# A change to a kernel

A Trainium2 kernel in raw Bass. Each change is traced through the code before it is run; then its result is given, and at the end why.

## The inputs

From the reference program:

~~~python
D_MODEL = 1024
BATCH = 1
SEQ = 256
DEPTH = 1
CHUNK = 64
CONV_DIM = D_MODEL
CONV_WIDTH = 31
GLA_HEADS = 4
GLA_DK = D_MODEL // 2
GLA_DV = D_MODEL
GLA_HK = GLA_DK // GLA_HEADS
GLA_HV = GLA_DV // GLA_HEADS
GATE_RANK = 16
GATE_TAU = 16.0
N_GROUPS = 8
EXPERTS_PER_GROUP = 8
N_EXPERTS = N_GROUPS * EXPERTS_PER_GROUP
TOP_K = 2
D_EXPERT = D_MODEL // 2
MOE_BLOCK = 128
LN_EPS = 1e-5
RMS_EPS = 1e-6
DEEPNORM_ALPHA = (2.0 * DEPTH) ** 0.25
DEEPNORM_BETA = (8.0 * DEPTH) ** -0.25
IN_SPLITS = (CONV_DIM, CONV_DIM, GLA_DK, GLA_DK, GLA_DV, GLA_DV, GATE_RANK, D_MODEL, D_MODEL)
D_IN_PROJ = sum(IN_SPLITS)
PLE_DIM = 256
EPS = 1e-6
LRU_WIDTH = 1024
LRU_BLOCKS = 8
LRU_BLOCK = LRU_WIDTH // LRU_BLOCKS
LRU_CONV = 4
LRU_C = 8.0
N_HEADS = 8
HEAD_DIM = 128
N_KV_HEADS = 2
GROUP = N_HEADS // N_KV_HEADS
ATTN_WIDTH = N_HEADS * HEAD_DIM
KV_WIDTH = N_KV_HEADS * HEAD_DIM
IDX_HEADS = 8
IDX_DIM = 64
TOPK_MAX = 256
Q_BLOCK = 128
N_BUCKETS = 32
MAX_DISTANCE = 128
D_FF = 3072
def setup_inputs(seed=0):
    out = dict(first_inputs(seed))
    for name, value in second_inputs(seed + 1).items():
        if name != "x":
            out[name + "_2"] = value
    return out
def setup_inputs(seed=0):
    import zlib
    import numpy as np
    out = dict(_drawn_inputs(seed))
    spreads = {}
    factors = {'b_in': 3.885,
     'conv_b': 3.681,
     'conv_ln_g': 2.86,
     'conv_ln_b': 5.34,
     'b_conv_out': 4.132,
     'b_gate_up': 3.554,
     'gla_norm_g': 3.708,
     'b_router_group': 6.873,
     'b_router_expert': 7.423,
     'lru_conv_b_2': 4.165,
     'lru_ba_2': 64.0,
     'lru_bx_2': 43.147,
     'q_norm_2': 8.0,
     'k_norm_2': 8.0,
     'ffn_conv_b_2': 8.0,
     'ple_norm_2': 7.568}
    for name, (base, spread) in spreads.items():
        noise = np.random.default_rng([zlib.crc32(name.encode()), seed]).standard_normal(out[name].shape)
        drawn = base * np.exp(spread * noise) if base else spread * noise
        out[name] = __import__('jax').numpy.asarray(drawn.astype(out[name].dtype))
    for name, factor in factors.items():
        out[name] = (out[name] * factor).astype(out[name].dtype)
    return out
~~~

## The kernel

This version passes the check below. Parts that the changes do not touch are left out, as marked.

~~~python
from contextlib import ExitStack
import numpy as np
import concourse.bass as bass
from concourse import mybir
ALU = mybir.AluOpType
ACT = mybir.ActivationFunctionType
F32 = mybir.dt.float32
F32R = mybir.dt.float32r
I32 = mybir.dt.int32
U32 = mybir.dt.uint32
AX_X = mybir.AxisListType.X
P = 128
T = 256
TT = T // P
D = 1024
DC = D // P
UNIT = 4096
# ... lines 18 to 27 left out
RANK = 16
TAU = 16.0
NG, EPG = 8, 8
NE = NG * EPG
# ... lines 32 to 36 left out
PACK = 4
GROUPS = NE // PACK
STEPS = 3
LOW_PIECES = 4
ALL_STEPS = GROUPS * STEPS
NH, NKV, HD = 8, 2, 128
QPK = NH // NKV
IH, ID = 8, 64
TOPK = 64
NB, MAXD = 32, 128
# ... lines 47 to 108 left out
BANK = _bank_table()
# ... lines 110 to 121 left out
def build(nc, a, out):
    with ExitStack() as ctx:
# ... lines 124 to 126 left out
        def S(name):
            if name not in sems:
                sems[name] = ctx.enter_context(nc.semaphore(name))
            return sems[name]
        banks = [ctx.enter_context(nc.psum_tensor(f"bank{i}", [P, 512], F32)) for i in range(8)]
        shapes = {"ring": [P, RING, UNIT], "slab": [P, 11, 2048], "rows": [P, 3, D]}
# ... lines 133 to 135 left out
        ring, slab, rows = (sb(name, shape) for name, shape in shapes.items())
        cols = sb("cols", [P, NCOLS])
        w_flr = sb("w_flr", [P, DC, STRIP])
        w_route = sb("w_route", [P, DC, NG + NE])
        b_route = sb("b_route", [P, NG + NE])
# ... lines 141 to 143 left out
        before = sb("before", [P, P])
        slots = sb("slots", [P, P])
        slots_i = sb("slots_i", [P, P], I32)
        numbers = sb("numbers", [P, NE])
        numbers_i = sb("numbers_i", [P, NE], I32)
# ... lines 149 to 151 left out
        meta_store = sb("meta", [P, GROUPS, 4 * PACK])
# ... lines 153 to 156 left out
        over = sb("over", [P, 1], I32)
        bias_dram = nc.dram_tensor("bias_scratch", (NH, 512), F32, kind="Internal").ap()
# ... lines 159 to 166 left out
        spare = [slab[:, 9:11, :], slab[:, 4:7:2, :]]
        apart = slab[:, 5:8:2, :]
        beside = (slab[:, 8, 0:D], slab[:, 8, D:2 * D], slab[:, 3, D:2 * D], rows[:, 0, :])
        xg = slab[:, 1, 0:1024].rearrange("p (c s) -> p c s", c=DC)
        silu_sb = slab[:, 1, 1024:1536]
        hid_t = slab[:, 1, 1536:2048].rearrange("p (m s) -> p m s", m=4)
        y_sb = slab[:, 2, 0:1024]
        hid = slab[:, 2, 1024:1536]
        spread = slab[:, 2, 1536:1792]
        sel = slab[:, 3, 0:256].rearrange("p (t j s) -> p t j s", t=TT, j=PACK)
        selw = slab[:, 3, 256:512].rearrange("p (t j s) -> p t j s", t=TT, j=PACK)
        ln2_pieces = slab[0:8, 2, 1792:2048]
        meta = meta_store[:].rearrange("p g (a j) -> p g a j", a=4)
        meta_f = slab[:, 3, 512:528].rearrange("p (a j) -> p a j", a=4)
        logit = slab[:, 2, 0:TT * 72].rearrange("p (t n) -> p t n", t=TT)
        mask = slab[:, 2, 256:256 + TT * NE].rearrange("p (t n) -> p t n", t=TT)
        mask_a = slab[:, 2, 384:384 + TT * NE].rearrange("p (t n) -> p t n", t=TT)
        mask_b = slab[:, 2, 512:512 + TT * NE].rearrange("p (t n) -> p t n", t=TT)
        picked = slab[:, 2, 640:640 + TT * 64].rearrange("p (t i g) -> p t i g", t=TT, i=EPG)
        e_log = slab[:, 2, 768:768 + TT * 8].rearrange("p (t n) -> p t n", t=TT)
        onehot = slab[:, 2, 784:784 + TT * 8].rearrange("p (t n) -> p t n", t=TT)
        e_exp = slab[:, 2, 800:800 + TT * 8].rearrange("p (t n) -> p t n", t=TT)
        kT = slab[:, 7, 0:512].rearrange("p (h t) -> p h t", h=NKV)
        v2 = slab[:, 7, 512:1024].rearrange("p (t n) -> p t n", t=TT)
        qiT = slab[:, 7, 1024:2048].rearrange("p (c t) -> p c t", c=4)
        kiT = slab[:, 8, 0:256]
        wi_rows = slab[0:IH, 9, 0:T]
        score = slab[:, 8, 256:768].rearrange("p (t s) -> p t s", t=TT)
        work = slab[:, 8, 768:1280].rearrange("p (t s) -> p t s", t=TT)
        k_sq = slab[:, 8, 1280:1792]
        wih = slab[:, 8, 1792:1808].rearrange("p (t h) -> p t h", t=TT)
        best = slab[:, 8, 1808:1816]
        q_scale = small[:, 0:TT * NH]
        qk_gain = small[:, 144:145]
        rel = [slab[:, s, :] for s in (6, 9)]
        lgt = slab[:, 4, :].rearrange("p (h s) -> p h s", h=NH)
        prob_t = slab[:, 5, :].rearrange("p (s h t) -> p s h t", s=TT, h=NH)
        hT = slab[:, 1:4, :].rearrange("p a (c t) -> p (a c) t", c=DC)
        turn_ = [banks[BANK[name][0]] for name in TASKS1[-8:]]
        acc = [turn_[0:2], turn_[2:4]]
        gate_bank, up_bank, low_bank, high_bank = turn_[4:8]
        pair_banks = (low_bank, high_bank, up_bank, acc[0][0])
        def states(n, h):
            s, at = ((10, 1024), (4, 0), (4, 1024), (7, 1024))[n]
            return slab[:, s, at + HV * h:at + HV * h + HV]
        kiwi = slab[:, 8, 512:512 + DC * 136]
        kiwi_parts = [slab[:, s, 512:512 + DC * 136].rearrange("p (c n) -> p c n", c=DC)[:, :, ID:136] for s in (7, 8)]
        rel_rows = slab[0:NB, 5, 1024:1024 + NH]
        buckets = slab[0:NB, 5, 1040:1040 + 511]
        rel_table = slab[0:NH, 5, 0:511]
        slotted = slab[:, 2, 896:1024]
        def indexer_head(j, m):
            return 4 * (j // 2) + j % 2 + 2 * m
        def square_sum(stage, t, h):
            return small[:, 80 + 8 * stage + 2 * t + h:81 + 8 * stage + 2 * t + h]
        def sum_count(stage, t, h):
            return 4 * stage + (2 * h + t if stage == 2 else 2 * t + h) + 1
        def rms_factor(stage, t):
            return small[:, 84 + 8 * stage + t:85 + 8 * stage + t]
        def rms_shift(stage, t):
            return small[:, 86 + 8 * stage + t:87 + 8 * stage + t]
        def bank(task):
            return banks[BANK[task][0]]
        def take_bank(task):
            b, use = BANK[task]
            if use:
                nc.tensor.wait_ge(S(f"bank_read{b}"), use)
            return bank(task)
        def full(ins, task):
            ins.then_inc(S(f"bank_full{BANK[task][0]}"), 1)
        def wait_full(eng, task):
            b, use = BANK[task]
            eng.wait_ge(S(f"bank_full{b}"), use + 1)
            return bank(task)
        def read(ins, task):
            ins.then_inc(S(f"bank_read{BANK[task][0]}"), 1)
        def wait_read(eng, *tasks):
            for task in tasks:
# ... lines 245 to 251 stand in the diff
            at = {(0, 1): (4, 5, "s0", "s1"), (0, 2): ("apart", "beside", 0, 1),
                  (1, 0): (2, 3, 4, 5), (1, 1): ("s0", "s1", 0, 1), (1, 2): (4, 5, "apart", "beside")}[group, i][j]
            if at == "beside":
                return beside
            return apart if at == "apart" else spare[int(at[1])] if isinstance(at, str) else ring_pair(at)
        def blocks(place, i):
            n = 512 if i < 2 else D
            if place is beside:
                return beside
# ... lines 261 to 268 stand in the diff
            else:
                wait_full(eng, name)
        def wait_landed(eng, part, name):
            n = UNITS[part].index(name)
            eng.wait_ge(S(f"unit_landed{n % STREAM}"), 16 * (part * (len(UNITS1) // STREAM + 1) + n // STREAM + 1))
        def split_count(part, name):
            return 2 * (part * len(SPLIT[0]) + SPLIT[part].index(name)) + part
        KIWI_COUNT = 2 * len(SPLIT[0])
        vector_halves = [split_count(0, "mix1_1") + 2, split_count(1, "mo1_1") + 2]
        def wait_low(eng, n):
            if n in vector_halves:
                eng.wait_ge(S("low_by_vector"), vector_halves.index(n) + 1)
            else:
                eng.wait_ge(S("low_ready"), n - sum(m < n for m in vector_halves))
        def halves(part, name):
            slot_, high = ring[:, UNITS[part].index(name) % STREAM, :], ring[:, STREAM + SPLIT[part].index(name) % 2, :]
            if by_rows(name):
                return [tuple(x[:, 2048 * h:2048 * h + 2048] for x in (slot_, high)) for h in range(2)]
            return [tuple(x.rearrange("p (c n) -> p c n", c=DC)[:, :, 256 * h:256 * h + 256] for x in (slot_, high))
                    for h in range(2)]
        def r32(ap):
            return bass.AP(parts[ap.tensor.name], ap.offset, ap.ap)
        xt_parts = (chan(8), chan(9))
        conv_parts = (chan(4), chan(3))
        gla_parts = (chan(5), chan(10))
        merged_parts = (chan(8), chan(1))
        xn_parts = (chan(0), rows[:, 0:2, :].rearrange("p a (c t) -> p (a c) t", c=4))
        xn3_parts = (chan(0), chan(9))
        xn3_both = slab[:, 0:10:9, :]
        def right_half(w, j):
            return slab[:, 4, 1024 * w + T * j:1024 * w + T * j + T]
        lru_parts = (chan(5), chan(1))
        att_parts = (chan(9), chan(6))
        merged2_parts = (chan(7), chan(3))
        hid_parts = (hT, slab[:, 6:9, :].rearrange("p a (c t) -> p (a c) t", c=DC))
        block = ctx.enter_context(nc.Block())
        @block.sync
        def _(sp):
            sp.dma_start(slab[:, 0, :], a["xT"]).then_inc(S("xt_landed"), 16)
            for n, name in enumerate(UNITS1):
                if n >= STREAM:
                    wait_used(sp, UNITS1[n - STREAM])
                if name == "yc3":
                    wait_full(sp, "csq_all")
                    sp.dma_start(tok(2), a["x"].rearrange("o (t p) d -> p (o t) d", p=P)).then_inc(S("x_landed"), 16)
                    wait_read(sp, "v0_1", "v1_1")
                    sp.dma_start(rows[:, 0, :], a["ln1_b"].partition_broadcast(P)).then_inc(S("x_landed"), 16)
                if n == 0:
                    for h, name_ in enumerate(("first_half_landed", "unit_landed0")):
                        cut = slice(256 * h, 256 * h + 256)
                        sp.dma_start(ring[:, 0, :].rearrange("p (c n) -> p c n", c=DC)[:, :, cut],
                                     a["units1"][0].rearrange("p (c n) -> p c n", c=DC)[:, :, cut]
                                     ).then_inc(S(name_), 16)
                else:
# ... lines 323 to 355 stand in the diff
            wait_used(sp, "yc1")
            first_quarter(0)
            wait_used(sp, "yc3")
            first_quarter(1)
            wait_read(sp, "yc0", "yc1", "yc2", "yc3")
            early_matrix(0, 1, 3)
            wait_used(sp, "mix0_1")
            first_quarter(2)
            early_matrix(0, 1, 1)
            wait_used(sp, "mix1_1")
            first_quarter(3)
            early_matrix(0, 1, 0)
            sp.wait_ge(S("x1_ready"), 2 * TT)
            early_matrix(0, 2, 1)
            sp.wait_ge(S("quarter_used"), 1)
            early_matrix(0, 2, 2)
            sp.wait_ge(S("quarter_used"), 2)
            early_matrix(0, 2, 3)
            sp.wait_ge(S("quarter_used"), 3)
            early_matrix(1, 0, 0)
            sp.wait_ge(S("step_done"), 1)
            early_matrix(1, 0, 1)
            sp.wait_ge(S("step_done"), 2)
            early_matrix(1, 0, 2)
            early_matrix(1, 0, 3)
            early_matrix(1, 1, 0)
            early_matrix(1, 1, 1)
            sp.wait_ge(S("step_done"), 3)
            early_matrix(1, 1, 2)
            early_matrix(1, 1, 3)
            early_matrix(1, 2, 2)
            early_matrix(1, 2, 3)
            sp.wait_ge(S("step_done"), 4)
            early_matrix(1, 2, 0)
            early_matrix(1, 2, 1)
            with sp.Fori(1, GROUPS // 2 - 1) as q:
                for h in range(2):
                    stream_group(2 * q + h, 2 * q + h, h)
            stream_group(GROUPS - 2, GROUPS - 2, 0)
            stream_group(GROUPS - 1, GROUPS - 1, 1, steps=(0, 1))
            sp.wait_ge(S("step_done"), ALL_STEPS - 2)
            for hf in range(2):
                for m in range(4):
                    last_piece(hf, m)
# ... lines 400 to 409 left out
            for n, _task in enumerate(UNITS2):
# ... lines 411 to 413 left out
                sp.dma_start(ring[:, s, :], a["units2"][n]).then_inc(S(f"unit_landed{s}"), 16)
# ... lines 415 to 421 left out
        def _(pool):
# ... lines 423 to 430 left out
            g.iota(numbers_i[:], pattern=[[1, NE]], base=0, channel_multiplier=0).then_inc(S("consts_begun"), 1)
# ... lines 432 to 477 left out
            pool.wait_ge(S("step_done"), 2 * STEPS)
            pool.dma_start(rel_rows, a["rel_bias"]).then_inc(S("small2_landed"), 16)
            pool.dma_start(buckets, a["buckets"]).then_inc(S("small2_landed"), 16)
# ... lines 481 to 506 left out
        def _(pe):
            mm = nc.tensor.matmul
            units = [0, 0]
            def unit(part=0, cols_=512):
# ... lines 511 to 513 left out
                w = ring[:, s, :].rearrange("p (c n) -> p c n", n=cols_)
# ... lines 515 to 517 left out
                high = ring[:, STREAM + SPLIT[part].index(name) % 2, :].rearrange("p (c n) -> p c n", n=cols_)
                return high, w, split_count(part, name)
            def products(out_, w, x, swap, wcol, xcol, half_, start=True, stop=True,
# ... lines 521 to 524 left out
                if not isinstance(w, tuple):
# ... lines 526 to 598 left out
            def turn_normed(src, pre, stage, t):
                for k in range(2):
                    pe.wait_ge(S("xn_half"), 4 * stage + 2 * t + k + 1)
                    o = take_bank(f"{pre}t{2 * t + k}")
                    for i in range(4):
                        c = 4 * k + i
                        last = nc.tensor.transpose(o[:, P * i:P * i + P], src[:, t, P * c:P * c + P], ident[:])
# ... lines 606 to 614 left out
            w = ring[:, 0, :].rearrange("p (c n) -> p c n", c=DC)
# ... lines 616 to 650 left out
            for t in range(TT):
                for hp in range(2):
                    tasks = [f"kv{4 * t + 2 * i + hp}" for i in range(2)]
                    o = [take_bank(task) for task in tasks]
                    for m in range(2):
                        h = 2 * hp + m
                        at = 1024 + 512 * t + P * h
                        for i, task in enumerate(tasks):
                            b = CHUNK * i
                            last = mm(o[i][:, HV * m:HV * m + HV], slab[b:b + CHUNK, 5, at:at + P],
# ... lines 661 to 713 left out
                        c = 4 * k + i
                        last = nc.tensor.transpose(o[:, P * i:P * i + P], tok(0)[:, t, P * c:P * c + P], ident[:])
                    full(last, f"x1t{2 * t + k}")
                o = take_bank(f"lg{t}")
                for c in range(DC):
                    if c % 4 == 0:
                        wait_read(pe, f"x1t{2 * t + c // 4}")
                    last = mm(o[:, 0:72], chan(1)[:, c, P * t:P * t + P], w_route[:, c, :],
                              start=c == 0, stop=c == DC - 1)
                full(last, f"lg{t}")
            def begin_sums(sums):
                for t, hf in sums:
                    mm(acc[t][hf][:], alphas[:], tok(0)[:, t, 512 * hf:512 * hf + 512], start=True, stop=False)
            wait_read(pe, *TASKS1[-8:-4])
            pe.wait_ge(S("consts_ready"), CONSTS)
            pe.wait_ge(S("x1_ready"), 2 * TT)
            begin_sums([(0, 1), (1, 0), (1, 1)])
            pe.wait_ge(S("mask_ready"), TT)
            o = take_bank("pos")
            mm(o[:, 0:64], before[:], mask[:, 0, :], start=True, stop=True)
            mm(o[:, 64:128], before[:], mask[:, 1, :], start=True, stop=False)
            mm(o[:, 64:128], ones[:], mask[:, 0, :], start=False, stop=True)
            mm(o[:, 128:192], ones[:], mask[:, 0, :], start=True, stop=False)
            full(mm(o[:, 128:192], ones[:], mask[:, 1, :], start=False, stop=True), "pos")
            keep_clock(5, pair_banks[3])
            wait_read(pe, "pos", "lg1")
            def gather_chunk(out_, c):
                for t in range(TT):
                    last = mm(out_, tok(0)[:, t, c::DC], sel[:, t, :, :].rearrange("p j s -> p (j s)"),
                              start=t == 0, stop=t == 1)
                return last
            def gather(number):
                pe.wait_ge(S("sel_ready"), number + 1)
                for c in range(DC):
                    last = gather_chunk((low_bank, high_bank)[c // 4][:, P * (c % 4):P * (c % 4) + P], c)
                last.then_inc(S("xg_full"), 1)
            def gather_pair(k):
                pe.wait_ge(S("sel_ready"), 1)
                for i in range(2):
                    last = gather_chunk(pair_banks[k][:, P * i:P * i + P], 2 * k + i)
                last.then_inc(S("xg_full" if k == 3 else "pair_gathered"), 1)
            def landed(i, step, use, group=None):
# ... lines 756 to 763 stand in the diff
                wt = landed(w, step, use, group)
                for c in range(DC):
                    for j in range(PACK):
                        last = mm(b[CAP * j:CAP * j + CAP, :], xg[:, c, CAP * j:CAP * j + CAP], wt[j][c],
                                  start=c == 0, stop=c == DC - 1, tile_position=(0, CAP * j))
                last.then_inc(S("step_done"), 1)
            def gate_by_quarters():
                for quarter in range(4):
                    if quarter % 2 == 0:
                        gather_pair(quarter)
                        gather_pair(quarter + 1)
                    pe.wait_ge(S(("pair0_copied", "pair1_copied", "xg0_copied", "xg1_copied")[quarter]), 1)
                    pe.wait_ge(S(f"unit_landed{quarter}"), 16 * (len(UNITS1) // STREAM + 1))
                    wt = ring[:, quarter, :].rearrange("p (e c n) -> p e c n", e=PACK, c=2)
                    for i in range(2):
                        c = 2 * quarter + i
                        for j in range(PACK):
                            last = mm(gate_bank[CAP * j:CAP * j + CAP, :], xg[:, c, CAP * j:CAP * j + CAP],
                                      wt[:, j, i, :], start=c == 0, stop=c == DC - 1, tile_position=(0, CAP * j))
                    last.then_inc(S("quarter_used" if quarter < 3 else "step_done"), 1)
            def turn_hidden(number):
                pe.wait_ge(S("hid_ready"), number + 1)
                for m in range(4):
                    last = nc.tensor.transpose(gate_bank[:, P * m:P * m + P], hid[:, m::4], ident[:])
                last.then_inc(S("hid_t_full"), 1)
            def turn_spread(number):
                pe.wait_ge(S("selw_ready"), number + 1)
                for t in range(TT):
                    last = nc.tensor.transpose(up_bank[:, P * t:P * t + P],
                                               selw[:, t, :, :].rearrange("p j s -> p (j s)"), ident[:])
                last.then_inc(S("spread_full"), 1)
            def down(number, step, use, group=None):
                pe.wait_ge(S("hid_t_copied"), number + 1)
                parts_ = landed(2, step, use, group)
                for m in range(4):
                    wt = [parts_[j][m] for j in range(PACK)]
                    for hf, b in enumerate((low_bank, high_bank)):
                        for j in range(PACK):
                            last = mm(b[CAP * j:CAP * j + CAP, :], hid_t[:, m, CAP * j:CAP * j + CAP],
                                      wt[j][:, 512 * hf:512 * hf + 512], start=m == 0, stop=m == 3,
                                      tile_position=(0, CAP * j))
                last.then_inc(S("step_done"), 1)
            def combine(number, again=False):
                pe.wait_ge(S("spread_copied"), number + 1)
                pe.wait_ge(S("y0_copied"), number + 1)
                pe.wait_ge(S("y1_copied"), number + 1)
                for t in range(TT):
                    for hf in range(2):
                        last = mm(acc[t][hf][:], spread[:, P * t:P * t + P], y_sb[:, 512 * hf:512 * hf + 512],
                                  start=False, stop=False, skip_group_check=again)
                last.then_inc(S("combined"), 1)
            def last_down(number, step, use):
# ... lines 816 to 825 stand in the diff
                                      tile_position=(0, CAP * j))
                    last.then_inc(S("step_done" if hf else "quarter_used"), 1)
                    if hf == 0:
                        pe.wait_ge(S("spread_copied"), number + 1)
                        pe.wait_ge(S("y0_copied"), number + 1)
                    else:
                        pe.wait_ge(S("y1_copied"), number + 1)
                    for t in range(TT):
                        last = mm(acc[t][hf][:], spread[:, P * t:P * t + P], y_sb[:, 512 * hf:512 * hf + 512],
                                  start=False, stop=True)
                        if hf == 0 and t == 1:
                            last.then_inc(S("tile_combined"), 1)
                        elif t == 0 and hf:
                            last.then_inc(S("tile_combined"), 1)
                last.then_inc(S("combined"), 1)
            def wait_xg(number):
                pe.wait_ge(S("xg0_copied"), number + 1)
                pe.wait_ge(S("xg1_copied"), number + 1)
            def group(number, h, pair, first=False, final=False):
                begun = number if pair is None else None
                pair = 0 if pair is None else pair
                if first:
                    gate_by_quarters()
                    gate_up(1, 1, 0, begun)
                    begin_sums([(0, 0)])
                else:
                    wait_xg(number)
                    gate_up(0, 3 * h, 3 * pair + 3 * h // 2, begun)
                    pe.wait_ge(S("spread_copied"), number)
                    combine(number - 1)
                    if not final:
                        gather(number + 1)
                    gate_up(1, 3 * h + 1, 3 * pair + (3 * h + 1) // 2, begun)
                turn_hidden(number)
                turn_spread(number)
                if not final and not first:
                    wait_xg(number + 1)
                if final:
                    last_down(number, 3 * h + 2, 3 * pair + (3 * h + 2) // 2)
                else:
                    down(number, 3 * h + 2, 3 * pair + (3 * h + 2) // 2, begun)
                if first:
# ... lines 868 to 870 left out
            def spread_ln2():
                pe.wait_ge(S("ln2_landed"), 32)
                pe.wait_ge(S("spread_copied"), GROUPS - 1)
                for i in range(2):
                    if i:
                        pe.wait_ge(S("ln2_copied"), 2)
                    for k in range(4):
                        at = T * (k % 2)
                        last = mm((gate_bank, up_bank)[k // 2][:, at:at + T],
# ... lines 880 to 884 left out
            group(0, 0, None, first=True)
            group(1, 1, None)
            with pe.Fori(1, GROUPS // 2 - 1) as q:
                for h in range(2):
                    group(2 * q + h, h, q)
            group(GROUPS - 2, 0, GROUPS // 2 - 1)
# ... lines 891 to 893 left out
            group(GROUPS - 1, 1, GROUPS // 2 - 1, final=True)
            keep_clock(6, up_bank)
            with pe.If(more > 0):
                with pe.Fori(1, ROUNDS) as r:
                    with pe.Fori(0, GROUPS // 2) as q:
                        for h in range(2):
                            n = r * GROUPS + 2 * q + h
                            use = 3 * GROUPS // 2 * r + 3 * q
# ... lines 902 to 905 left out
                            gate_up(0, 3 * h, use + 3 * h // 2)
                            gate_up(1, 3 * h + 1, use + (3 * h + 1) // 2)
                            turn_hidden(n)
                            turn_spread(n)
                            down(n, 3 * h + 2, use + (3 * h + 2) // 2)
# ... lines 911 to 916 left out
            full(mm(o[0:NH, 0:511], rel_rows, buckets, start=True, stop=True), "relb")
# ... lines 918 to 1058 left out
        def _(act):
            A = nc.scalar.activation
            def per_chunk(tasks, dst, func, bias=None, scale=1.0, first=0):
                for i, task in enumerate(tasks):
                    o = wait_full(act, task)
                    for m in range(2):
                        c = first + 2 * i + m
                        b = col(bias, c) if bias else 0.0
                        ins = A(dst[:, c, :], o[:, T * m:T * m + T], func, bias=b, scale=scale)
# ... lines 1068 to 1102 left out
            for j in range(2):
                b, use = BANK[f"dec{j}"]
                act.wait_ge(S(f"bank_read{b}"), use)
# ... lines 1106 to 1118 left out
            for h in range(H1):
# ... lines 1120 to 1122 left out
                dst = chan(10)[:, 2 * h:2 * h + 2, :].rearrange("p a t -> p (a t)")
                read(A(dst, o[:, 0:512], ACT.Copy, scale=HK ** -0.5), f"o{h}")
                wait_read(act, f"o{h}")
                A(chan(5)[:, 2 * h:2 * h + 2, :].rearrange("p a t -> p (a t)"), dst, ACT.Square
# ... lines 1127 to 1146 left out
            A(o[:, 0:T], o[:, 0:T], ACT.Sqrt, bias=eps_ln[:], scale=1.0 / (STRIP * D)).then_inc(S("csq_root"), 1)
# ... lines 1148 to 1179 left out
            def take_pair(k, done):
                act.wait_ge(S("pair_gathered"), k + 1)
                A(slab[:, 1, 256 * k:256 * k + 256], pair_banks[k][:, 0:256], ACT.Copy).then_inc(S(done), 1)
            def take_xg(number, beside=True):
                act.wait_ge(S("xg_full"), number + 1)
                if beside:
                    act.wait_ge(S("step_done"), STEPS * number - 1)
                A(slab[:, 1, 0:512], low_bank[:], ACT.Copy).then_inc(S("xg0_copied"), 1)
            def silu_gate(number):
                act.wait_ge(S("step_done"), STEPS * number + 1)
# ... lines 1190 to 1193 left out
            def take_y(number, last=False):
                if last:
                    act.wait_ge(S("quarter_used"), 4)
                else:
                    act.wait_ge(S("step_done"), STEPS * number + STEPS)
# ... lines 1199 to 1224 left out
            with act.If(more > 0):
                with act.Fori(1, ROUNDS) as r:
                    with act.Fori(0, GROUPS) as it:
                        n = r * GROUPS + it
                        take_xg(n, beside=False)
# ... lines 1230 to 1244 left out
            def rms_root(stage, t):
                act.wait_ge(S("rms_sum"), sum_count(stage, t, 1))
                act.wait_ge(S("rms_shift"), 2 * stage + t + 1)
                A(rms_factor(stage, t), square_sum(stage, t, 1), ACT.Sqrt, bias=rms_shift(stage, t), scale=1.0 / D
# ... lines 1249 to 1287 left out
            read(A(rel_table, o[0:NH, 0:511], ACT.Copy), "relb")
            wait_read(act, "relb")
            act.dma_start(bias_dram[:, 0:511], rel_table).then_inc(S("relb_stored"), 16)
            def load_bias(t):
                src = bass.AP(bias_dram.tensor, bias_dram.offset + P * t, [[1, P], [512, NH], [1, T]])
                act.dma_start(slab[:, 2, :].rearrange("p (h j) -> p h j", h=NH), src
# ... lines 1294 to 1366 left out
            for t in range(TT):
# ... lines 1368 to 1371 left out
                for h in range(NH):
# ... lines 1373 to 1469 left out
        def _(dve):
# ... lines 1471 to 1482 left out
            def long_conv(half_, base, between):
                src, dst, done = chan(2), chan(3), "conv_tap"
# ... lines 1485 to 1487 left out
                for lag in range(CONV_W):
                    j = CONV_W - 1 - lag
                    for c, sum_ in zip(chunks, sums):
                        wc = col("conv_w", CONV_W * c + j)
                        if lag == 0:
                            ins = ts(sum_, src[:, c, :], wc, col("conv_b", c), ALU.mult, ALU.add)
                        else:
                            dve.wait_ge(S(done), base + n - 3)
                            out_ = dst[:, c, lag:T] if lag == CONV_W - 1 else sum_[:, lag:T]
                            ins = stt(out_, src[:, c, 0:T - lag], wc, sum_[:, lag:T], ALU.mult, ALU.add)
                        ins.then_inc(S(done), 1)
# ... lines 1499 to 1501 left out
                for i in range(2):
                    c = 4 * half_ + 2 * i
                    v.tensor_copy(dst[:, c:c + 2, 0:CONV_W - 1],
                                  banks[FEW + i][:].rearrange("p (m t) -> p m t", m=2)[:, :, 0:CONV_W - 1]
                                  ).then_inc(S(done), 1)
                    n += 1
                dve.wait_ge(S(done), base + n)
                return base + n
            def bank_conv(tasks, dst, w, width, bias, first, done, base):
# ... lines 1511 to 1513 left out
                for lag in range(width):
                    for c in chunks:
                        src = o[c // 2][:, T * (c % 2):T * (c % 2) + T]
                        wc = col(w, width * (first + c) + width - 1 - lag)
                        if lag == 0:
                            ins = ts(dst[:, c, :], src, wc, col(bias, first + c), ALU.mult, ALU.add)
                        else:
                            dve.wait_ge(S(done), base + len(chunks) * (lag - 1) + c + 1)
                            ins = stt(dst[:, c, lag:T], src[:, 0:T - lag], wc, dst[:, c, lag:T], ALU.mult, ALU.add)
                        if lag == width - 1 and c % 2:
                            read(ins, tasks[c // 2])
                        else:
                            ins.then_inc(S(done), 1)
# ... lines 1527 to 1616 left out
            for c in range(DC):
                ins = stt(chan(3)[:, c, :], o[:, 0:T], -1.0 / (STRIP * D), chan(3)[:, c, :], ALU.mult, ALU.add)
# ... lines 1619 to 1749 left out
            den, w0, w1 = small[:, 188:190], small[:, 190:192], small[:, 24:26]
# ... lines 1751 to 1754 left out
            tt(w1, w0, small[:, 36:38], ALU.mult).then_inc(S("route_step"), 1)
# ... lines 1756 to 1759 left out
            for t in range(TT):
                stt(meta[:, :, 2 + t, :], mask_b[:, t, :].rearrange("p (g j) -> p g j", j=PACK), w1[:, t:t + 1],
                    mask_a[:, t, :].rearrange("p (g j) -> p g j", j=PACK), ALU.mult, ALU.add
# ... lines 1763 to 1768 left out
            for t in range(TT):
                ts(meta[:, :, t, :], slotted[:, NE * t:NE * t + NE].rearrange("p (g j) -> p g j", j=PACK),
                   -1.0, None, ALU.add).then_inc(S("meta_ready"), 1)
            def choose(f, number):
                m = meta_store[:, bass.ds(f, 1), :] if not isinstance(f, int) else meta_store[:, f:f + 1, :]
                v.tensor_copy(slab[:, 3, 512:528], m.rearrange("p a b -> p (a b)")).then_inc(S("metaf_ready"), 1)
                dve.wait_ge(S("metaf_ready"), number + 1)
                tt(sel, slots[:].rearrange("p (a j s) -> p a j s", a=1, j=PACK).broadcast_to([P, TT, PACK, CAP]),
                   meta_f[:, 0:2, :].rearrange("p t (j a) -> p t j a", a=1).broadcast_to([P, TT, PACK, CAP]),
                   ALU.is_equal).then_inc(S("sel_ready"), 1)
            def weigh(number):
                dve.wait_ge(S("sel_ready"), number + 1)
                tt(selw, sel, meta_f[:, 2:4, :].rearrange("p t (j a) -> p t j a", a=1).broadcast_to([P, TT, PACK, CAP]),
# ... lines 1782 to 1785 left out
            def hidden(number):
                dve.wait_ge(S("silu_ready"), number + 1)
                dve.wait_ge(S("step_done"), STEPS * number + 2)
# ... lines 1789 to 1792 left out
            def take_y(number):
                dve.wait_ge(S("step_done"), STEPS * number + STEPS)
# ... lines 1795 to 1821 left out
            def last_stats(t, hf):
                at = 160 + 12 * t + 6 * hf
                return v.bn_stats(small[:, at:at + 6], acc[t][hf][:])
# ... lines 1825 to 1852 left out
            def rms_shifted(stage, t):
                dve.wait_ge(S("rms_sum"), sum_count(stage, t, 0))
                ts(rms_shift(stage, t), square_sum(stage, t, 0), 1.0 / D, 1e-6, ALU.mult, ALU.add
# ... lines 1856 to 1985 left out
            for t in range(TT):
# ... lines 1987 to 1992 left out
                for j in range(4):
                    o = wait_full(dve, f"log{t}_{j}")
                    dst = lgt[:, 2 * j:2 * j + 2, 0:n]
                    for m in range(2):
                        h = 2 * j + m
                        bias = slab[:, 2, T * h:T * h + T][:, ::-1][:, 0:n]
                        stt(o[:, T * m:T * m + n], o[:, T * m:T * m + n], q_scale[:, NH * t + h:NH * t + h + 1], bias,
                            ALU.mult, ALU.add).then_inc(S("bias_added"), 1)
                    dve.wait_ge(S("bias_added"), NH * t + 2 * j + 2)
                    read(tt(dst, o[:].rearrange("p (m s) -> p m s", m=2)[:, :, 0:n],
# ... lines 2003 to 2012 left out
                tt(lgt[:, :, 0:n], lgt[:, :, 0:n],
                   small[:, 136:144].rearrange("p (h a) -> p h a", a=1).broadcast_to([P, NH, n]), ALU.mult
# ... lines 2015 to 2053 left out
            def gate_conv(i, n):
                dst = half(5, i % 2)
                for c in range(4):
                    add_halves(i, 0, c)
                for lag in range(FFN_W):
                    for c in range(4):
                        o, wc = bank(f"fg{i}_{c}"), col("ffn_w", FFN_W * (4 * i + c) + FFN_W - 1 - lag)
                        if lag == 0:
                            dve.wait_ge(S("halves_added"), 8 * i + c + 1)
                            ins = ts(dst[:, c, :], o[:, 0:T], wc, col("ffn_b", 4 * i + c), ALU.mult, ALU.add)
                        else:
                            dve.wait_ge(S("ffn_tap"), n + 4 * (lag - 1) + c + 1)
                            ins = stt(dst[:, c, lag:T], o[:, 0:T - lag], wc, dst[:, c, lag:T], ALU.mult, ALU.add)
# ... lines 2067 to 2115 left out
def _bucket_rows():
    dist = np.maximum(np.arange(511) - (T - 1), 0)
    exact = NB // 2
    far = exact + (np.log(np.maximum(dist, 1).astype(np.float32) / exact) / np.float32(np.log(MAXD / exact))
                   * (NB - exact)).astype(np.int32)
    bucket = np.where(dist < exact, dist, np.minimum(far, NB - 1))
    return (np.arange(NB)[:, None] == bucket[None, :]).astype(np.float32)
def _unit(w):
    return w.reshape(-1, P, w.shape[1]).transpose(1, 0, 2).reshape(P, -1)
def _layout(i):
    f = {k: np.asarray(v) for k, v in i.items()}
    w_in, b_in = f["w_in"][0], f["b_in"][0]
    at = np.cumsum([0, D, D, 512, 512, D, D, RANK, D, D])
    ca, cg, q, k, vv, r, fl, ga, gb = (w_in[:, at[j]:at[j + 1]] for j in range(9))
    bca, bcg, bq, bk, bv, br, bfl, bga, bgb = (b_in[at[j]:at[j + 1]] for j in range(9))
    def two(w):
        return [w[:, 0:512], w[:, 512:1024]]
    first = [cg[:, :512], ca[:, :512], cg[:, 512:], ca[:, 512:], k] + two(vv) + [q] + two(r) + two(ga) + two(gb)
    first += two(f["w_conv_out"][0]) + two(f["w_gla_out"][0]) + two(f["w_out"][0])
    units1 = np.stack([_unit(w) for w in first])
    w2 = f["w_in_2"][0]
    at = np.cumsum([0, D, D, D, 256, 256, 512, 64, 8, D, D])
    lx, lg, q2, k2, v2, qi, ki, wi, gc, gd = (w2[:, at[j]:at[j + 1]] for j in range(10))
    up = f["w_up_2"][0]
    down = f["w_down_2"][0]
    second = two(lx) + two(lg) + [np.concatenate([k2, v2], 1), qi]
    units2 = [_unit(w) for w in second]
    units2.append(np.concatenate([f["lru_wa_2"][0], f["lru_wx_2"][0]]).transpose(1, 0, 2).reshape(P, -1))
    units2 += [_unit(w) for w in two(q2) + two(gc) + two(f["w_lru_br_2"][0]) + two(gd) + two(f["w_attn_br_2"][0])
               + two(f["w_out_2"][0])]
    for j in range(6):
        units2 += [_unit(up[:, 512 * j:512 * j + 512]), _unit(up[:, FF + 512 * j:FF + 512 * j + 512])]
    for u in range(2):
        for j in range(3):
            units2.append(_unit(down[D * j:D * j + D, 512 * u:512 * u + 512]))
    units2.append(_unit(f["w_ple_proj_2"][0]))
    units2 += [_unit(w) for w in two(f["w_ple_gate_2"][0])]
    full2 = np.zeros((len(units2), P, UNIT), np.float32)
    for j, w in enumerate(units2):
        full2[j, :, :w.shape[1]] = w
    def per_channel(x):
        return x.reshape(-1, P).T
    cols = np.zeros((P, NCOLS), np.float32)
    def put(name, x):
        cols[:x.shape[0], COLS[name]:COLS[name] + x.shape[1]] = x
    for name, x in (("b_conv_a", bca), ("b_conv_g", bcg), ("b_q", bq), ("b_k", bk), ("b_r", br), ("b_ga", bga),
                    ("b_gb", bgb), ("conv_b", f["conv_b"]), ("cln_g", f["conv_ln_g"]), ("cln_b", f["conv_ln_b"]),
                    ("b_co", f["b_conv_out"]), ("b_gate", f["b_gate_up"]), ("gla_g", f["gla_norm_g"]),
                    ("mix_norm", f["mix_norm_2"]), ("lru_b", f["lru_conv_b_2"]), ("lru_ba", f["lru_ba_2"]),
                    ("lru_bx", f["lru_bx_2"]), ("lam", f["lru_lambda_2"]), ("q_norm", f["q_norm_2"]),
                    ("k_norm", f["k_norm_2"]), ("ffn_norm", f["ffn_norm_2"]), ("ffn_b", f["ffn_conv_b_2"]),
                    ("ple_norm", f["ple_norm_2"])):
        put(name, per_channel(x))
# ... lines 2169 to 2179 stand in the diff
        "w_route": np.ascontiguousarray(_unit(route).reshape(P, DC, NG + NE)),
        "b_route": np.concatenate([f["b_router_group"][0], f["b_router_expert"][0]]),
        "w_kiwi": np.ascontiguousarray(_unit(np.concatenate([ki, ki, wi], 1))),
        "rel_bias": f["rel_bias_2"], "buckets": _bucket_rows(),
        "pT": np.ascontiguousarray(_unit(f["p_2"][0, 0].T)),
    }
def kernel(**inputs):
    import concourse.bacc as bacc
    from concourse.bass_utils import run_bass_kernel_spmd
    nc = bacc.Bacc("TRN2", target_bir_lowering=False, num_devices=1)
    arrays, aps = {}, {}
    for name, x in _layout(inputs).items():
        x = np.ascontiguousarray(x)
        arrays[f"in_{name}"] = x
        aps[name] = nc.dram_tensor(f"in_{name}", x.shape, mybir.dt.from_np(x.dtype), kind="ExternalInput").ap()
    out = nc.dram_tensor("out", (1, T, D), F32, kind="ExternalOutput").ap()
    build(nc, aps, out)
    return run_bass_kernel_spmd(nc, [arrays], core_ids=[0]).results[0]["out"]
~~~

## The check

Each version is built for the chip and then run in the instruction-level simulator with its race detector on. The run must end, and the outputs must be finite and agree with the reference within bounds. A version can fail by a data race, a semaphore race, a deadlock, NaN or inf, wrong values, a read of memory that it has not written, or a refusal by the build. The simulator fills memory that was never written with NaN and refuses most reads of bytes that still belong to an earlier tile.

## Change 1, to the kernel above

~~~diff
--- before.py
+++ after.py
@@ -245,7 +245,9 @@
                 b, use = BANK[task]
                 eng.wait_ge(S(f"bank_read{b}"), use + 1)
         def slot(step, j):
-            return ring_pair(j) if step % 2 == 0 else (ring_pair(4), ring_pair(5), spare[0], spare[1])[j]
+            return ring_pair(j) if step % 2 == 0 else (ring_pair(4), ring_pair(5), slab[:, 4:6, :], slab[:, 6:8, :])[j]
+        def slot_pair(step, k):
+            return (ring[:, 2 * k:2 * k + 2, :], (ring[:, 4:6, :], slab[:, 4:8, :])[k])[step % 2]
         def ring_pair(j):
             return ring[:, j, :].rearrange("p (a b) -> p a b", a=2)
         def early(group, i, j):
@@ -261,8 +263,8 @@
             return [place[:, n * c // 2048, n * c % 2048:n * c % 2048 + n] for c in range(UNIT // n)]
         def wait_early(eng, group, i):
             eng.wait_ge(S(f"early_landed{group}{i}"), 16 * PACK + (32 if i == 2 else 0))
-        def wait_expert(eng, step, j, use):
-            eng.wait_ge(S(f"expert_landed{step % 2}{j}"), 16 * (use - STEPS + 1))
+        def wait_pair(eng, step, k, use):
+            eng.wait_ge(S(f"pair_landed{step % 2}{k}"), 16 * (use - STEPS + 1))
         def wait_used(eng, name):
             if "/" in name:
                 eng.wait_ge(S("down_used"), 2 * int(name[2]) + int(name[-1]))
@@ -323,33 +325,32 @@
                     sp.dma_start(ring[:, n % STREAM, :], a["units1"][STORED1.index(name)]).then_inc(S(f"unit_landed{n % STREAM}"), 16)
                 if n == 0:
                     sp.dma_start(cols[:], a["cols"]).then_inc(S("cols_landed"), 16)
-            def expert_matrix(group, i, j, step):
-                name, at = ("w1", "w3", "w2")[i], bass.ds(PACK * group + j, 1)
-                src = a[name][at] if not isinstance(group, int) else a[name][PACK * group + j:PACK * group + j + 1]
-                sp.dma_start(slot(step, j), src.rearrange("e (p a c) n -> p (e a) (c n)", p=P, a=2)
-                             ).then_inc(S(f"expert_landed{step % 2}{j}"), 16)
+            def expert_pair(group, i, k, step):
+                name, at = ("w1", "w3", "w2")[i], bass.ds(PACK // 2 * group + k, 1)
+                src = a[name][at] if not isinstance(group, int) else a[name][PACK // 2 * group + k:PACK // 2 * group + k + 1]
+                sp.dma_start(slot_pair(step, k).rearrange("p a b -> p (a b)"), src.rearrange("e p n -> p (e n)")
+                             ).then_inc(S(f"pair_landed{step % 2}{k}"), 16)
+            def one_matrix(i, e):
+                return a[("w1", "w3", "w2")[i]][e // 2][:, UNIT * (e % 2):UNIT * (e % 2) + UNIT]
             def early_matrix(group, i, j):
                 place, landed_ = early(group, i, j), S(f"early_landed{group}{i}")
-                src = a[("w1", "w3", "w2")[i]][PACK * group + j].rearrange("(p c) n -> p c n", p=P)
+                src = one_matrix(i, PACK * group + j)
                 if place is beside:
-                    sp.dma_start(slab[:, 8, :], src[:, 0:2, :].rearrange("p c n -> p (c n)")).then_inc(landed_, 16)
-                    sp.dma_start(beside[2], src[:, 2, :]).then_inc(landed_, 16)
-                    sp.dma_start(beside[3], src[:, 3, :]).then_inc(landed_, 16)
+                    sp.dma_start(slab[:, 8, :], src[:, 0:2 * D]).then_inc(landed_, 16)
+                    sp.dma_start(beside[2], src[:, 2 * D:3 * D]).then_inc(landed_, 16)
+                    sp.dma_start(beside[3], src[:, 3 * D:4 * D]).then_inc(landed_, 16)
                 else:
-                    sp.dma_start(place, src.rearrange("p (a c) n -> p a (c n)", a=2)).then_inc(landed_, 16)
+                    sp.dma_start(place, src.rearrange("p (a n) -> p a n", a=2)).then_inc(landed_, 16)
             def first_quarter(quarter):
-                src = a["w1"][0:PACK].rearrange("e (p c) n -> p e c n", p=P)[:, :, 2 * quarter:2 * quarter + 2, :]
-                sp.dma_start(ring[:, quarter, :].rearrange("p (e c n) -> p e c n", e=PACK, c=2), src
-                             ).then_inc(S(f"unit_landed{quarter}"), 16)
+                sp.dma_start(ring[:, quarter, :], a["w1_first"][quarter]).then_inc(S(f"unit_landed{quarter}"), 16)
             def last_piece(hf, m):
-                src = a["w2"][NE - PACK:NE].rearrange("e (p c) n -> p e c n", p=P)[:, :, m, 512 * hf:512 * hf + 512]
-                dst = slot(5, m)[:, hf, :].rearrange("p (e n) -> p e n", e=PACK)
-                sp.dma_start(dst, src).then_inc(S(f"last_landed{m}" if hf else f"expert_landed1{m}"), 16)
+                done = f"last_landed{hf}{m}" if hf or m % 2 == 0 else f"pair_landed1{m // 2}"
+                sp.dma_start(slot(5, m)[:, hf, :], a["w2_last"][hf, m]).then_inc(S(done), 16)
             def stream_group(group, number, h, steps=range(STEPS)):
                 for i in steps:
                     sp.wait_ge(S("step_done"), STEPS * number + i - 1)
-                    for j in range(PACK):
-                        expert_matrix(group, i, j, h + i)
+                    for k in range(PACK // 2):
+                        expert_pair(group, i, k, h + i)
             wait_used(sp, "yg3")
             early_matrix(0, 1, 2)
             early_matrix(0, 2, 0)
@@ -756,8 +757,8 @@
                 if group is not None:
                     wait_early(pe, group, i)
                     return [blocks(early(group, i, j), i) for j in range(PACK)]
-                for j in range(PACK):
-                    wait_expert(pe, step, j, use)
+                for k in range(PACK // 2):
+                    wait_pair(pe, step, k, use)
                 return [blocks(slot(step, j), i) for j in range(PACK)]
             def gate_up(w, step, use, group=None):
                 b = (gate_bank, up_bank)[w]
@@ -816,10 +817,10 @@
                 pe.wait_ge(S("hid_t_copied"), number + 1)
                 for hf, b in enumerate((low_bank, high_bank)):
                     for m in range(4):
-                        if hf:
-                            pe.wait_ge(S(f"last_landed{m}"), 16)
+                        if hf or m % 2 == 0:
+                            pe.wait_ge(S(f"last_landed{hf}{m}"), 16)
                         else:
-                            wait_expert(pe, step, m, use)
+                            wait_pair(pe, step, m // 2, use)
                         for j in range(PACK):
                             last = mm(b[CAP * j:CAP * j + CAP, :], hid_t[:, m, CAP * j:CAP * j + CAP],
                                       slot(step, m)[:, hf, 512 * j:512 * j + 512], start=m == 0, stop=m == 3,
@@ -2169,11 +2170,16 @@
     put("b_flr", bfl[:, None])
     for name, x in (("conv_w", f["conv_w"]), ("lru_w", f["lru_conv_w_2"]), ("ffn_w", f["ffn_conv_w_2"])):
         put(name, x[0].reshape(x.shape[1], -1, P).transpose(2, 1, 0).reshape(P, -1))
+    def by_pairs(w):
+        return w.reshape(NE // 2, 2, P, UNIT).transpose(0, 2, 1, 3).reshape(NE // 2, P, 2 * UNIT)
+    w1_first = f["w1"][0][0:PACK].reshape(PACK, P, 4, 2, 512).transpose(2, 1, 0, 3, 4).reshape(4, P, UNIT)
+    w2_last = f["w2"][0][NE - PACK:].reshape(PACK, P, 4, 2, 512).transpose(3, 2, 1, 0, 4).reshape(2, 4, P, UNIT // 2)
     route = np.concatenate([f["w_router_group"][0], f["w_router_expert"][0]], 1)
     return {
         "xT": np.ascontiguousarray(_unit(f["x"][0].T)), "x": f["x"],
         "cols": cols, "units1": units1, "units2": full2,
-        "w1": f["w1"][0], "w3": f["w3"][0], "w2": f["w2"][0],
+        "w1": by_pairs(f["w1"][0]), "w3": by_pairs(f["w3"][0]), "w2": by_pairs(f["w2"][0]),
+        "w1_first": w1_first, "w2_last": w2_last,
         "w_flr": np.ascontiguousarray(_unit(fl).reshape(P, DC, RANK)), "w_gate_up": f["w_gate_up"][0],
         "b_v": bv, "b_out": f["b_out"][0], "ln1_g": f["ln1_g"][0], "ln1_b": f["ln1_b"][0],
         "ln2_g": f["ln2_g"][0], "ln2_b": f["ln2_b"][0],
~~~

### Trace

1. The diff, in order.
 - `slot`: the odd-step slots 2 and 3 move from `spare[0]` (slab 9,10) and `spare[1]` (slab 4,6) to `slab[:, 4:6, :]` and `slab[:, 6:8, :]`. `slot_pair` is new: ring 0-1 and 2-3, or ring 4-5 and slab 4-7.
 - `wait_expert` becomes `wait_pair`, on semaphores `pair_landed{0,1}{0,1}`.
 - `expert_matrix` becomes `expert_pair`. `one_matrix`, `early_matrix`, `first_quarter`, `last_piece` and `stream_group` read repacked DRAM arrays, and `last_landed{hf}{m}` is new.
 - `landed` waits on two pairs.
 - `last_down` waits on the new names.
 - `_layout`: `by_pairs`, `w1_first`, `w2_last`.

2. Packing. `by_pairs` turns (64, 1024, 512) into (32, 2, 128, 4096), then (32, 128, 8192). Partition p of an expert holds its rows 8p to 8p+7, which is what the old `(p a c)` split gave. For w2 (64, 512, 1024), partition p holds rows 4p to 4p+3. `one_matrix` takes columns 4096*(e%2) of pair e//2. For e=5 that is pair 2, columns 4096 to 8191, the same matrix. In the `beside` branch, 0:2D, 2D:3D and 3D:4D are row chunks c=0,1, then 2, then 3. This closes.

3. First quarters and last pieces. `w1_first` reshapes to (e, p, quarter, i, n) and transposes to (quarter, p, e, i, n). PE reads `p (e c n)` with c=2, so it agrees. `w2_last` reshapes to (e, p, m, hf, n) and transposes to (hf, m, p, e, n), 2048 wide. `slot(5, m)[:, hf, :]` is 2048 wide and PE takes `512 * j`, so it agrees. `kernel` makes every array contiguous.

4. Shapes of `expert_pair`. `ring[:, 0:2, :]` is 2 x 4096 and `slab[:, 4:8, :]` is 4 x 2048; both flatten to 8192 contiguous elements. The source is 1 x 128 x 8192 as `p (e n)`, also 8192. Within slab 4-7, expert 2 fills 4,5 and expert 3 fills 6,7, matching `slot(odd, 2)` and `slot(odd, 3)`. Both sides have 128 partitions on dim 0, which the DMA rule in the Trainium skill's DMA page requires of the SBUF side.

5. Counts. Do the waits meet the right increments? Group 2 step 1 (h=0) is odd: use = 3*1 + (0+1)//2 = 3, threshold 16*(3-3+1) = 16, the first odd load. Group 3 gate: use 3+3//2 = 4, threshold 32. Group 3 down: use 3+5//2 = 5, threshold 48. For the last group GROUPS//2-1 = 7, down: use 21+2 = 23, threshold 336, the 21st increment. The 20 earlier odd loads give 320, and `last_piece(0, 1)` adds the 21st to `pair_landed10`, while `last_piece(0, 3)` adds it to `pair_landed11`. Pieces m=0,2 of hf 0 and all of hf 1 have their own names, one increment of 16 each. The counts close.

6. When does the stream overwrite the early matrices? For group 2, `stream_group` step 0 waits `step_done` >= 3*2+0-1 = 5 and fills ring 0-3. Group 1 up (step 5) used s0, s1, ring 0, ring 1, and group 1 gate used ring 2-5, so ring 0-3 is free. Ring 4,5 were refilled for group 1 down. Step 1 waits `step_done` >= 6 and fills ring 4,5 and slab 4-7. Group 1 down used ring 4, ring 5, `apart` (slab 5,7) and `beside`; it is step 6, so those reads are over. s1 (slab 4,6) was last read at step 5. As far as weights go, this closes. At the end, `last_piece` waits for ALL_STEPS-2 = 46, which is the last group's gate, the last odd-slot reader before it.

7. Slab 5 and 7 are new members of the steady stream: before the change, the odd slots used slab 9,10,4,6, and slab 5 and 7 were idle once `apart` was consumed. Does anything else live there after step 6? The table of views has `rel_rows = slab[0:NB, 5, 1024:1024 + NH]`, that is partitions 0-31, columns 1024-1031, and `buckets = slab[0:NB, 5, 1040:1040 + 511]`, columns 1040-1550.

8. Who writes those, and when? Pool: `pool.wait_ge(S("step_done"), 2 * STEPS)`, then `pool.dma_start(rel_rows, a["rel_bias"])` and `pool.dma_start(buckets, a["buckets"])`. 2*STEPS = 6, the moment slab 5 stopped being a weight place in the old layout. No hunk touches these lines. They are read by PE after the whole expert loop: `mm(o[0:NH, 0:511], rel_rows, buckets, ...)`.

9. Overlap in time. The SP load for group 2 step 1, k=1 writes all of `slab[:, 4:8, :]`, including slab 5 columns 0-2047 on partitions 0-31, after `step_done` >= 6. The Pool DMAs write slab 5 columns 1024-1031 and 1040-1550 after the same `step_done` >= 6. SP does not wait for `small2_landed` in the printed stream, and Pool's printed wait names no `pair_landed`. Could the shared DMA engines order them? The Trainium skill's DMA page says nothing orders DMAs apart from a wait on the completion semaphore. So two writes of the same bytes stand unordered.

10. Further consequences. PE's read of slab 5 for group 2 up, after `pair_landed11` >= 16, is also unordered with Pool's write. Each later odd step (group 3 gate and down, and so on to the last pieces) rewrites slab 5, so `rel_rows` and `buckets` would hold expert weights when the bias matmul reads them. Even an unseen order between the two DMAs would leave wrong relative-position bias values.

11. Remaining places. `rel_table` (slab 5, columns 0-510) is written by ScalarE after that matmul, later than the expert loop. `xg`, `hid`, `sel` and their like are in slab 1-3, and `chan(0)`/`tok(0)` is outside 4-7. Lines 400-421, the sync stream for extra rounds, are left out and need no verdict.

12. Weighing. Packing, shapes and counts hold. The forecast rests on slab 5: the SP pair load and the Pool loads of `rel_rows` and `buckets` both start at `step_done` 6 and overlap on every schedule without an ordering wait. The race detector should meet this at group 2, well before the wrong bias could reach the output.

Verdict before the run: it fails with a data race (chance of passing: 3 in 100).

### Result

The version failed with a data race.

~~~text
RaceCondition: Single-core race (core 0)
WRITE(slab) without proper synchronization with prior op WRITE(slab) that updates small2_landed to 16, but this WRITE only waited on small2_landed >= 0. Both are SDMA packets (numbered per (queue, engine) ring, over the whole run, in the order their producers registered them): prior is packets on SWDGE queue 0 (qPoolDynamic) engines 0,1,2,3,4,5,6,7,8,9,10,11,12,13,14,15 (#12 on engine 0); current is packets on HWDGE queue of SP (qSPDynamicHW) engines 0,1,2,3,4,5,6,7,8,9,10,11,12,13,14,15 (#56 on engine 0): different DMA queues, and nothing but a waited semaphore orders packets across queues. R [cut]
Prior Instruction I-635 :  PL DMACopy wait:S[step_done]>=6 out=[dt.float32@slab_set+11264:[[22528, 32], [1, 8]]] in=[dt.float32@in_rel_bias_set:[[8, 32], [1, 8]]] queue=qPoolDynamic mode=Copy oob_is_err=True cce_op=AluOpType.bypass single_packet=False ant_dge_precooked=False  update:S[small2_landed]+=16
Current Instruction I-169 :  SP DMACopy out=[dt.float32@slab_set+8192:[[22528, 128], [1, 8192]], R64[SP_bcreg0_lo:SP_bcreg0_hi]] in=[dt.float32@in_w3_set:R[SP_tmp_164][[8192, 128], [1, 8192]], R64[SP_bcreg0_lo:SP_bcreg0_hi]] queue=qSPDynamicHW mode=Copy oob_is_err=True cce_op=AluOpType.bypass single_packet=False ant_dge_precooked=True  update:S[pair_landed11]+=16
~~~

## Trying a fix

Steps 8 to 10 found it: I-635 loads `rel_rows` at `step_done` >= 6; I-169, from `w3` into slab rows 4-7, crosses it, with only `small2_landed` >= 0 waited; the message is cut after "R". Waiting alone would lose the table. `kiwi_parts` might threaten row 7 likewise.

~~~diff
--- before.py
+++ after.py
@@ -212,6 +212,6 @@
         kiwi = slab[:, 8, 512:512 + DC * 136]
         kiwi_parts = [slab[:, s, 512:512 + DC * 136].rearrange("p (c n) -> p c n", c=DC)[:, :, ID:136] for s in (7, 8)]
-        rel_rows = slab[0:NB, 5, 1024:1024 + NH]
-        buckets = slab[0:NB, 5, 1040:1040 + 511]
+        rel_rows = w_route[0:NB, :, :].rearrange("p c n -> p (c n)")[:, 0:NH]
+        buckets = w_route[0:NB, :, :].rearrange("p c n -> p (c n)")[:, 16:16 + 511]
         rel_table = slab[0:NH, 5, 0:511]
         slotted = slab[:, 2, 896:1024]
@@ -246,7 +246,9 @@
                 eng.wait_ge(S(f"bank_read{b}"), use + 1)
         def slot(step, j):
-            return ring_pair(j) if step % 2 == 0 else (ring_pair(4), ring_pair(5), slab[:, 4:6, :], slab[:, 6:8, :])[j]
+            return ring_pair(j) if step % 2 == 0 else (ring_pair(4), ring_pair(5), slab[:, 4:6, :], slab[:, 9:11, :])[j]
         def slot_pair(step, k):
-            return (ring[:, 2 * k:2 * k + 2, :], (ring[:, 4:6, :], slab[:, 4:8, :])[k])[step % 2]
+            fives = slab[:, 1:11, :].rearrange("p (a b) n -> p a b n", a=2)
+            odd = (ring[:, 4:6, :], fives[:, :, 3:5, :].rearrange("p a b n -> p a (b n)"))
+            return (ring[:, 2 * k:2 * k + 2, :], odd[k])[step % 2]
         def ring_pair(j):
             return ring[:, j, :].rearrange("p (a b) -> p a b", a=2)
@@ -329,5 +331,5 @@
                 name, at = ("w1", "w3", "w2")[i], bass.ds(PACK // 2 * group + k, 1)
                 src = a[name][at] if not isinstance(group, int) else a[name][PACK // 2 * group + k:PACK // 2 * group + k + 1]
-                sp.dma_start(slot_pair(step, k).rearrange("p a b -> p (a b)"), src.rearrange("e p n -> p (e n)")
+                sp.dma_start(slot_pair(step, k), src.rearrange("e p (x n) -> p (e x) n", x=2)
                              ).then_inc(S(f"pair_landed{step % 2}{k}"), 16)
             def one_matrix(i, e):
~~~

The tables move into `w_route`, whose 8 * 72 = 576 columns hold 527 and whose printed reads precede the first step. The pair keeps one DMA, now into slab rows 4, 5, 9 and 10, free after step 6, so row 7 leaves the stream. Pair counts are unchanged. Risks are the two-block destination pattern, an unseen later use of `w_route`, or another unseen use of slab 5; the printed views favour a pass. Chance of passing: 72 in 100.

The patched version passed the check.

The run confirms that the collision is gone and the two-block load works; the patched version was not run on a chip. It cures the fault and adds no wait; the slab pair of each odd step loses its contiguous destination. "Waiting alone would lose the table" is too wide: loading after the stream's last write of slab 5, and after PE's last read of it as weights, would keep it. The `kiwi_parts` threat guessed at left-out lines.

## Why change 1 failed

Before the change slab 5 held weights only as half of `apart`, last read at step 6, so Pool's wait was enough. Now the stream returns to it. The Trainium skill's DMA page gives the rule: only a waited completion semaphore orders such DMAs. A chip would be harmed too: by the code, later odd loads overwrite slab 5 before PE multiplies `rel_rows` by `buckets` (not run).

The trace in hindsight. Steps 7 to 9 decided it, and the message confirms their pair and Pool's count of 6. Step 4 is too strict as worded: "128 partitions on dim 0, which the DMA rule ... requires"; the rule is that the partition comes from dim 0, and it sets no need for 128. Step 11 is false: "Lines 400-421, the sync stream for extra rounds, are left out"; part is printed, and it loads `units2`. Step 11 also guessed that `tok(0)` and `chan(0)` lie outside slab 4-7, since their definitions are left out. Step 7 asks about slab 7 as well but lists only views of slab 5. Step 9's "nothing orders DMAs apart from a wait" is too wide: within one ring a later packet's write comes after an earlier packet's read, which does not order these two writes. Step 12's "overlap on every schedule" is too strong: the two loads are unordered, so some schedule may keep them apart in time. Step 5's thresholds 16, 32, 48 and 336 recount correctly. The patched version keeps the packing and counts, which settles those doubts in the simulator. Step 10's wrong bias was not run in the failing version; the patched version removes its cause.

To carry over. When a streaming slot is moved or widened over a shared buffer, list every named view of the newly covered rows, and check each one's writer and last reader against the waits of the stream.
